# A change to a kernel

A Trainium2 kernel in raw Bass. Each change is traced through the code before it is run; then its result is given, and at the end why.

## The inputs

From the reference program:

~~~python
D_MODEL = 1024
BATCH = 1
SEQ = 1024
DEPTH = 2
DEC_BATCH = 8
DEC_SEQ = 1
PAST_LEN = 256
PAGE_SIZE = 128
N_A_LAYERS = DEPTH // 2
N_B_LAYERS = DEPTH - N_A_LAYERS
HG_HEADS = 8
HG_DK = D_MODEL // HG_HEADS
HG_DV = D_MODEL // HG_HEADS
CHUNK = 64
DA_HEADS = 4
DA_HEAD_DIM = D_MODEL // (2 * DA_HEADS)
Q_BLOCK = 128
N_BUCKETS = 32
MAX_DISTANCE = 128
D_FF = ((-(-8 * D_MODEL // 3)) + 255) // 256 * 256
EPS = 1e-6
kernel_name = 'yoco_hgrn2_diffattn_decode_step'
_drawn_inputs = setup_inputs
def setup_inputs(seed: int = 0) -> dict:
    key = jax.random.key(seed)
    ks = jax.random.split(key, 26)
    n_pages = PAST_LEN // PAGE_SIZE
    n_used = DEC_BATCH * n_pages
    n_pool = n_used + max(1, n_used // 4)
    f32 = jnp.float32
    def nrm(k, shape, scale):
        return jax.random.normal(k, shape, f32) * scale
    def gain(k, shape):
        return 1.0 + 0.02 * jax.random.normal(k, shape, f32)
    kv_shape = (n_pool, PAGE_SIZE, DA_HEADS, 2 * DA_HEAD_DIM)
    page_table = jax.random.permutation(ks[5], n_pool)[:n_used].reshape(DEC_BATCH, n_pages).astype(jnp.int32)
    return {
        'x_prompt': nrm(ks[0], (BATCH, SEQ, D_MODEL), 1.0),
        'x_sample': nrm(ks[1], (DEC_BATCH, DEC_SEQ, D_MODEL), 1.0),
        'cache_k': nrm(ks[2], kv_shape, 1.0),
        'cache_v': nrm(ks[3], kv_shape, 1.0),
        'state_hgrn': nrm(ks[4], (N_A_LAYERS, DEC_BATCH, HG_HEADS, HG_DK, HG_DV), 0.3),
        'page_table': page_table,
        'w_in_a': nrm(ks[6], (N_A_LAYERS, D_MODEL, 4 * D_MODEL), D_MODEL ** -0.5),
        'lower_bound': nrm(ks[7], (N_A_LAYERS + 1, D_MODEL), 0.1),
        'gnorm_a': gain(ks[8], (N_A_LAYERS, D_MODEL)),
        'w_out_a': nrm(ks[9], (N_A_LAYERS, D_MODEL, D_MODEL), D_MODEL ** -0.5),
        'w_q_b': nrm(ks[10], (N_B_LAYERS, D_MODEL, D_MODEL), D_MODEL ** -0.5),
        'lambda_q1': nrm(ks[11], (N_B_LAYERS, DA_HEAD_DIM), 0.1),
        'lambda_k1': nrm(ks[12], (N_B_LAYERS, DA_HEAD_DIM), 0.1),
        'lambda_q2': nrm(ks[13], (N_B_LAYERS, DA_HEAD_DIM), 0.1),
        'lambda_k2': nrm(ks[14], (N_B_LAYERS, DA_HEAD_DIM), 0.1),
        'subln_b': gain(ks[15], (N_B_LAYERS, 2 * DA_HEAD_DIM)),
        'w_out_b': nrm(ks[16], (N_B_LAYERS, D_MODEL, D_MODEL), D_MODEL ** -0.5),
        'kv_norm': gain(ks[17], (D_MODEL,)),
        'w_kv': nrm(ks[18], (D_MODEL, 2 * D_MODEL), D_MODEL ** -0.5),
        'rel_bias': nrm(ks[19], (N_BUCKETS, DA_HEADS), 0.5),
        'norm_mix': gain(ks[20], (DEPTH, D_MODEL)),
        'norm_ffn': gain(ks[21], (DEPTH, D_MODEL)),
        'w_gate_up': nrm(ks[22], (DEPTH, D_MODEL, 2 * D_FF), D_MODEL ** -0.5),
        'w_down': nrm(ks[23], (DEPTH, D_FF, D_MODEL), D_FF ** -0.5),
        'norm_final': gain(ks[24], (D_MODEL,)),
    }
def setup_inputs(seed=0):
    import zlib
    import numpy as np
    out = dict(_drawn_inputs(seed))
    spreads = {}
    factors = {'gnorm_a': 4.17,
     'lambda_q2': 64.0,
     'lambda_k2': 29.721,
     'subln_b': 28.805,
     'kv_norm': 2.875,
     'norm_ffn': 2.76,
     'norm_final': 7.886,
     'lambda_q1': 2.81}
    for name, (base, spread) in spreads.items():
        noise = np.random.default_rng([zlib.crc32(name.encode()), seed]).standard_normal(out[name].shape)
        drawn = base * np.exp(spread * noise) if base else spread * noise
        out[name] = __import__('jax').numpy.asarray(drawn.astype(out[name].dtype))
    for name, factor in factors.items():
        out[name] = (out[name] * factor).astype(out[name].dtype)
    return out
~~~

## The kernel

This version passes the check below. Parts that the changes do not touch are left out, as marked.

~~~python
import math
from contextlib import ExitStack
import numpy as np
import concourse.bass as bass
from concourse import mybir
F32 = mybir.dt.float32
F32R = mybir.dt.float32r
BF16 = mybir.dt.bfloat16
I32 = mybir.dt.int32
U16 = mybir.dt.uint16
ALU = mybir.AluOpType
ACT = mybir.ActivationFunctionType
AX = mybir.AxisListType.X
P = 128
D = 1024
C = D // P
SEQ = 1024
NB = SEQ // P
DEC = 8
T = SEQ + DEC
NT = 3
TS = T // NT
# ... lines 23 to 30 left out
EPS = 1e-6
# ... lines 32 to 51 left out
def build(nc, i, o):
    ctx = ExitStack()
    with ctx:
# ... lines 55 to 64 left out
        X = place("resid", [P, C, T])
        xh_at = cursor[0]
        XH = place("act_hi", [P, C, T], F32R)
        xl_at = cursor[0]
        XL = place("act_lo", [P, C, T], F32R)
        XH32 = at("act_hi_scratch", [P, C, T], F32, xh_at)
        XL32 = at("act_whole", [P, C, T], F32, xl_at)
# ... lines 72 to 76 left out
        RS = place("rstd", [P, T])
        ident = place("ident", [P, P])
        ones = place("ones", [P, P])
        pick = place("pick", [P, 16])
        CT = place("vectors", [P, 80])
        lbv = place("lower_bound_cols", [P, C])
        oml = place("one_minus_lb", [P, C])
        tmp8 = place("tmp8", [P, 3 * C])
        lam = place("lam", [P, 8])
        epst = place("eps_col", [P, 1])
        lnt = place("ln_table", [P, 1])
# ... lines 88 to 92 left out
        frs = place("final_rstd", [P, NB + 1])
# ... lines 94 to 99 left out
        PS = ctx.enter_context(nc.psum_tensor("ps", [P, 8, 512], F32))
        x_spill = nc.dram_tensor("x_spill", (P, C * T), F32, kind="Internal").ap()
# ... lines 102 to 122 stand in the diff
        proj_full = sem("proj_full")
        proj_free = sem("proj_free")
        ffn_down_full = sem("ffn_down_full")
# ... lines 126 to 234 left out
        xs_in = sem("xs_in")
        const_step = sem("const_step")
        consts = sem("consts")
        vec_in = sem("vec_in")
        vec_full = sem("vec_full")
        lam_full = sem("lam_full")
        ys_full = sem("ys_full")
        vec_ready = sem("vec_ready")
        vec_exp = sem("vec_exp")
        vec_step = sem("vec_step")
        chunk_in = [sem(f"chunk_in{c}") for c in range(C)]
        io_full = [sem(f"io_full{s}") for s in range(2)]
        io_copied = [sem(f"io_copied{s}") for s in range(2)]
        y_out = [sem(f"y_out{s}") for s in range(2)]
        OPENED = 1
        def vec(n):
            return CT[:, 8 * n:8 * n + 8]
        G_MIX0, G_MIX1, G_FFN0, G_FFN1, G_KV, G_FIN, G_GN, LB0, LB1 = range(9)
        SUBLN = 72
        def tile(t):
            return slice(t * TS, (t + 1) * TS)
# ... lines 256 to 269 left out
        xs = part("x_stage", [P, NB, D])
        xss = part("x_stage_sample", [DEC, D])
# ... lines 272 to 343 left out
        OR = at("o_rows", [DEC, D], F32, arena + 39936)
        RWS = [at(f"new_rows{s}", [DEC, D], F32, arena + 44032 + s * 4096) for s in range(2)]
        SQF = at("squares_b", [P, 3, SEQ], F32, arena + 52224)
        QR = at("q_rows", [DEC, D], F32, pb_at + 12288)
# ... lines 348 to 358 stand in the diff
            return NORMS.index(ph)
        def whole_before(ph):
            return C * WHOLE.index(ph)
        def hi_before(ph):
            return C * SCALINGS.index(ph)
        def groups_before(ph):
            return 2 * C * NT // 2 * PROJECTIONS.index(ph)
# ... lines 366 to 379 left out
        def rows_b(h, n):
            return () if h == 0 else (LAST_ROWS_B if h == AH - 1 else ROWS_B)[n]
        def fills(table, h, n):
# ... lines 383 to 393 stand in the diff
                sp.wait_ge(w_split, n + OPENED)
                for dst, src in parts:
                    sp.dma_start(dst, src).then_inc(w_staged, 16)
# ... lines 397 to 421 left out
            for b in range(NB):
                sp.dma_start(xs[:, b, :], x_rows[b]).then_inc(chunk_in[b], 16)
            sp.dma_start(xss[:], i["x_sample"].rearrange("b a d -> (b a) d")).then_inc(xs_in, 16)
# ... lines 425 to 455 left out
            def query(b):
                sp.dma_start(QBC[b % 2][:], bass.AP(q_rows.tensor, b * D, [[0, P], [1, D]])).then_inc(dq_in[b % 2], 16)
# ... lines 458 to 494 left out
            for b in range(NB):
                sp.wait_ge(io_copied[0], IO_BEFORE[0] + b + 1)
                sp.wait_ge(io_copied[1], IO_BEFORE[1] + b + 1)
                sp.dma_start(y_rows[b], YT[b][:]).then_inc(y_out[b % 2], 16)
            sp.wait_ge(io_copied[0], IO_BEFORE[0] + NB + 1)
# ... lines 500 to 503 left out
        def _(pool):
            pool.sem_inc(w_split, 1)
            k = [0]
            def step(ins):
                k[0] += 1
                ins.then_inc(const_step, 1)
                pool.wait_ge(const_step, k[0])
            g = nc.gpsimd
            step(g.memset(ident[:], 0.0))
# ... lines 513 to 521 stand in the diff
                step(g.memset(v, 1.0))
                step(g.affine_select(out=v, in_=v, compare_op=ALU.is_ge, fill=0.0, base=0,
                                     pattern=[[-bs, n], [0, half]], channel_multiplier=1))
                step(g.affine_select(out=v, in_=v, compare_op=ALU.is_ge, fill=0.0, base=half - 1,
                                     pattern=[[bs, n], [0, half]], channel_multiplier=-1))
            step(g.memset(dmask[:], 0.0))
            step(g.affine_select(out=dmask[:], in_=dmask[:], compare_op=ALU.not_equal, fill=1.0,
                                 base=0, pattern=[[-1, P]], channel_multiplier=1))
            step(g.memset(SA[:], 0.0))
            g.memset(stat[:], 0.0).then_inc(consts, 1)
# ... lines 532 to 537 stand in the diff
                    pool.wait_ge(norm_acc, (nth("kv") + 1) * (C - 1))
                pool.wait_ge(w_staged, n * 32 + 32)
                if gain is not None:
                    w3 = WST[:].rearrange("p (k n) -> p k n", k=C)
                    for u in range(4):
                        last = g.tensor_tensor(w3[:, 2 * u:2 * u + 2, :], w3[:, 2 * u:2 * u + 2, :],
                                               vec(gain)[:, 2 * u:2 * u + 2].unsqueeze(2).to_broadcast([P, 2, 256]), ALU.mult)
# ... lines 545 to 549 left out
                for part in parts:
                    last = g.tensor_tensor(hi[:, part], WST[:, part], ones[:, 0:1].to_broadcast([P, quarter]), ALU.mult)
# ... lines 552 to 560 left out
            def hg_decay(h):
                pool.wait_ge(hg_f_ready, h + 1)
                pool.wait_ge(s0_in, h * 16 + 16)
                g.tensor_tensor(S0[:], S0[:], F[:, SEQ:T].unsqueeze(2).to_broadcast([P, DEC, P]), ALU.mult).then_inc(hg_s0f, 1)
# ... lines 565 to 578 left out
        def _(pe):
# ... lines 580 to 592 left out
            def norm_sum(ph):
                pe.wait_ge(norm_acc, (nth(ph) + 1) * (C - 1))
                pe.matmul(PS[:, 6, :], ones[:], RS[:, 0:512], start=True, stop=True)
                pe.matmul(PS[:, 7, :], ones[:], RS[:, 512:SEQ], start=True, stop=True).then_inc(late_ss_full, 1)
            def norm_sum_sample(ph):
                pe.wait_ge(late_ln, 2 * LATE.index(ph) + 1)
                pe.matmul(PS[:, 6, 0:DEC], ones[:], RS[:, SEQ:T], start=True, stop=True).then_inc(late_ss_full, 1)
            def first_slab(ph, slot, signal, before, outs=2, sums_at=None, banks_after=None):
                wh = WH[slot][:].rearrange("p (k m n) -> p k m n", k=C, m=2)
                wl = WL[slot][:].rearrange("p (k m n) -> p k m n", k=C, m=2)
                for k in range(C):
                    pe.wait_ge(operand_split, hi_before(ph) + k + 1)
                    for m in range(outs):
                        for t in range(NT):
                            if k == 0 and banks_after:
                                pe.wait_ge(banks_after[0], banks_after[1] + 3 * m + t)
                            last = split_product(PS[:, 3 * m + t, 0:TS], wh[:, k, m, :], wl[:, k, m, :],
                                                 XH[:, k, tile(t)], XL[:, k, tile(t)], k == 0, k == C - 1)
# ... lines 611 to 615 left out
                        norm_sum(ph)
                    elif sums_at and k == sums_at + 1:
                        norm_sum_sample(ph)
# ... lines 619 to 629 stand in the diff
                    pe.wait_ge(w_split, n + 1 + OPENED)
                    if first and ph == "f0":
                        first_slab("ffn0", slot, ffn_gu_full, (proj_full, 24 + OPENED), sums_at=3, banks_after=(proj_free, 25))
                        return
                    if first:
                        pe.wait_ge(wob_free, 24)
                        pe.wait_ge(d_act, D_ACT["ss"])
                        first_slab("ffn1", slot, ffn_gu_full, None, sums_at=2)
                        return
                    for m in range(2):
                        for t in range(NT):
# ... lines 641 to 671 left out
                down(NPAIR - 1, (NPAIR - 1) % 2, (n0 + 3 * NPAIR - 1) % 2, n0 + 3 * NPAIR - 1,
                     (ffn_down_full, F * 12 + 24 * (NPAIR - 1) + OPENED))
            pe.sem_inc(ffn_down_free, 2)
# ... lines 675 to 700 stand in the diff
                group(s, m, t, t).then_inc(hg_full, 1)
                if m == 0 and t == 0:
                    retire(hg_full, idx)
# ... lines 704 to 706 left out
            def hg_norm(h):
                pe.wait_ge(hg_osq, h + 1)
                pe.wait_ge(hg_state_ready, (h + 1) * NB)
                for t in range(NT):
                    last = pe.matmul(PS[:, 5 + t, 0:TS], ones[:], RS[:, tile(t)], start=True, stop=True)
# ... lines 712 to 1033 left out
            def wob_group(w):
# ... lines 1035 to 1040 left out
                pe.wait_ge(operand_split, hi_before("wob") + C)
                if t == 2:
                    pe.wait_ge(d_dve, D_DVE["split"])
# ... lines 1044 to 1075 left out
            def fin_turn(b):
                for u in range(2):
                    if b >= 2:
                        pe.wait_ge(io_copied[u], IO_BEFORE[u] + b - 1)
                    for c in range(4):
                        last = pe.transpose(PS[:, 4 + 2 * u + b % 2, c * P:(c + 1) * P],
# ... lines 1082 to 1088 stand in the diff
                last = pe.matmul(dst, SQ[:, (C - 1) % SQN, span], ones[:, 0:1], start=False, stop=True)
            last.then_inc(fin_ss_full, 1)
            pe.wait_ge(fin_ready, C)
            for b in range(NB):
                fin_turn(b)
            for u in range(2):
                for c in range(4):
                    last = pe.transpose(PS[0:DEC, u, c * P:(c + 1) * P], XL32[:, 4 * u + c, SEQ:T], ident[:])
            last.then_inc(ys_full, 1)
        @block.scalar
        def _(act):
# ... lines 1100 to 1104 left out
                    ("lambda_k1", 75, 1), ("lambda_q2", 76, 1), ("lambda_k2", 77, 1)]
            for name, r, n in rows:
                src = bass.AP(i[name].tensor, 0, [[P, n], [1, P]])
# ... lines 1108 to 1138 stand in the diff
                a.activation(RS[:, 0:SEQ], PS[:, 6:8, :].rearrange("p u n -> p (u n)"), ACT.Ln, bias=epst[:],
                             scale=1.0 / D).then_inc(late_ln, 1)
                act.wait_ge(late_ss_full, 2 * LATE.index(ph) + 2)
                a.activation(RS[:, SEQ:T], PS[:, 6, 0:DEC], ACT.Ln, bias=epst[:], scale=1.0 / D).then_inc(late_ln, 1)
                act.wait_ge(late_ln, 2 * LATE.index(ph) + 2)
                a.activation(RS[:], RS[:], ACT.Exp, scale=-0.5).then_inc(late_rs, 1)
            def square(ph, m):
                if m >= SQN:
                    act.wait_ge(norm_acc, nth(ph) * (C - 1) + 1)
                a.activation(SQ[:, m % SQN, :], X[:, m, :], ACT.Square).then_inc(norm_sq, 1)
            def finish_projection(ph, norm_ph, gain):
                for m in range(C):
# ... lines 1151 to 1153 left out
                    a.activation(XH[:, m, :], X[:, m, :], ACT.Copy, scale=vec(gain)[:, m:m + 1]).then_inc(hi_ready, 1)
                    square(norm_ph, m)
            def finish_last():
                for m in range(C):
                    act.wait_ge(ffn_down_free, m * 3 + (2 * NPAIR * 12 + 24 * (NPAIR - 1) + 5))
                    square("fin", m)
                    a.activation(XL32[:, m, :], X[:, m, :], ACT.Copy, scale=vec(G_FIN)[:, m:m + 1]).then_inc(fin_ready, 1)
            def finish_first():
                for m in range(C):
                    act.wait_ge(ffn_down_free, m * 3 + (24 * (NPAIR - 1) + 5))
                    act.dma_start(x_spill[:, m * T:(m + 1) * T], X[:, m, :]).then_inc(x_spilled, 16)
                    a.copy(XH[:, m, :], X[:, m, :]).then_inc(hi_ready, 1)
                    square("kv", m)
            def split_hi(ph):
# ... lines 1168 to 1175 stand in the diff
                r, t = q // 3, q % 3
                if t == 0:
                    if r == 0 and h > 1:
# ... lines 1179 to 1190 left out
                a.activation(dst[:, tile(t)], PS[:, t, 0:TS], func).then_inc(hg_free, 1)
            def hg_gates(h):
                act.wait_ge(hg_free, h * 12 + 12)
                a.activation(F[:], F[:], ACT.Identity, scale=oml[:, h:h + 1], bias=lbv[:, h:h + 1]).then_inc(hg_f_ready, 1)
# ... lines 1195 to 1198 left out
                a.activation(K[h % 2][:], F[:], ACT.Identity, scale=-1.0, bias=ones[:, 0:1]).then_inc(hg_k_ready, 1)
            rs3 = RS[:].rearrange("p (t n) -> p t n", t=NT)
            def hg_rstd(h):
                act.wait_ge(hg_on_full, h + 1)
                a.activation(rs3, PS[:, 5:8, 0:TS], ACT.Ln, bias=epst[:], scale=1.0 / P).then_inc(hg_oln, 1)
                act.wait_ge(hg_oln, h + 1)
                a.activation(RS[:], RS[:], ACT.Exp, scale=-0.5).then_inc(hg_ors, 1)
# ... lines 1206 to 1208 left out
            def woa_hi(c, src):
                a.copy(XH[:, c, :], src).then_inc(hi_ready, 1)
            def hg_head(h, more):
                if not more:
                    act.wait_ge(hg_o_out, 16 * EARLY)
                    for c in range(EARLY):
                        act.dma_start(XL32[:, c, :], o_spill[:, c * T:(c + 1) * T]).then_inc(chunk_in[c], 16)
# ... lines 1216 to 1223 left out
                for u in range(2):
                    act.wait_ge(hg_vt_full, h * 2 + u + 1)
                    a.copy(VT[:, 4 * u:4 * u + 4, :], PS[:, 5 + u, :].rearrange("p (b n) -> p b n", b=4)).then_inc(hg_vt_ready, 1)
# ... lines 1227 to 1232 left out
                if not more:
                    for c in range(EARLY):
                        act.wait_ge(chunk_in[c], 32)
                        woa_hi(c, XL32[:, c, :])
                    act.wait_ge(hg_o_out, 16 * (EARLY + 1))
                    act.dma_start(XL32[:, EARLY, :], o_spill[:, EARLY * T:(EARLY + 1) * T]).then_inc(chunk_in[EARLY], 16)
# ... lines 1239 to 1241 left out
                for u in range(2):
                    act.wait_ge(hg_kst_full, h * 2 + u + 1)
                    a.copy(HKT[:, 4 * u:4 * u + 4, :], PS[:, 5 + u, :].rearrange("p (b n) -> p b n", b=4)).then_inc(hg_kst_ready, 1)
# ... lines 1245 to 1336 left out
            def at_exps(i):
                n = i % NB
                act.wait_ge(at_max, i + 1)
                for e in range(2):
                    last = a.activation(PB[:, i % 2 + e, 0:(n + 1) * P], PB[:, i % 2 + e, 0:(n + 1) * P], ACT.Exp,
                                        bias=stat[:, i % 2, e:e + 1], accum_out=stat[:, i % 2, 2 + e:3 + e])
# ... lines 1343 to 1351 left out
            def at_square(i):
# ... lines 1353 to 1355 left out
                a.activation(OSQ[:].rearrange("p (c n) -> p c n", c=2), QA[:, 2 * h:2 * h + 2, n * P:(n + 1) * P], ACT.Square,
                             scale=1.0 / 16, accum_out=ms[:, n:n + 1]).then_inc(at_ms, 1)
# ... lines 1358 to 1432 left out
            a.copy(DB[:], PS[0:64, 4, 0:PAST + 1]).then_inc(d_act, 1)
# ... lines 1434 to 1436 left out
            for c in (6, 7):
                a.copy(XH[:, c, EARLY_ROWS * P:SEQ], QA[:, c, EARLY_ROWS * P:SEQ]).then_inc(late_hi, 1)
            act.wait_ge(d_dve, D_DVE["max"])
            a.activation(DLG[:], DLG[:], ACT.Exp, bias=DST[:, 0:1], accum_out=DST[:, 1:2]).then_inc(d_act, 1)
# ... lines 1441 to 1444 left out
            a.copy(DAN[:], PS[:, 6, 0:64]).then_inc(d_act, 1)
            for s in range(2):
                act.wait_ge(new_turned, s + 1)
                a.copy(RWS[s][:].rearrange("p (u n) -> p u n", u=2), PS[0:DEC, 5:7, :]).then_inc(new_rows, 1)
            act.wait_ge(pv_full, DEC)
            a.copy(OR[:].rearrange("p (u n) -> p u n", u=2), PS[0:DEC, 3:5, :]).then_inc(d_act, 1)
            act.wait_ge(d_dve, D_DVE["o"])
            a.activation(DSQ[:], DO[:], ACT.Square).then_inc(d_act, 1)
            act.wait_ge(d_pe, D_PE["ss_full"])
            a.copy(DSQ[:].rearrange("p c b -> p (c b)"), PS[:, 3, 0:64]).then_inc(d_act, 1)
            act.wait_ge(d_dve, D_DVE["ss_sum"])
            a.activation(DRS[:], DRS[:], ACT.Ln, bias=epst[:], scale=1.0 / 256).then_inc(d_act, 1)
            act.wait_ge(d_act, D_ACT["rstd"])
            a.activation(DRS[:], DRS[:], ACT.Exp, scale=-0.5).then_inc(d_act, 1)
            act.wait_ge(d_dve, D_DVE["scaled"])
            a.copy(XH[:, :, SEQ:T], DG[:]).then_inc(d_act, 1)
# ... lines 1461 to 1464 left out
            for j in range(C):
                act.wait_ge(wob_free, 16 + j + 1)
                if j > 3:
                    act.wait_ge(norm_acc, nth("ffn1") * (C - 1) + j - 3)
                dst = SQF[:, (j - 1) % 3, :] if j else PS[:, 6:8, :].rearrange("p u n -> p (u n)")
                a.activation(dst, X[:, (j + 4) % C, 0:SEQ], ACT.Square).then_inc(norm_sq, 1)
            a.activation(SQS[:], X[:, :, SEQ:T], ACT.Square).then_inc(d_act, 1)
            for m in range(C):
                a.activation(XH[:, m, :], X[:, m, :], ACT.Copy, scale=vec(G_FFN1)[:, m:m + 1]).then_inc(hi_ready, 1)
# ... lines 1474 to 1479 left out
            a.activation(frs[0:DEC, NB:NB + 1], PS[0:DEC, 3, NB:NB + 1], ACT.Ln, bias=epst[0:DEC, :], scale=1.0 / D).then_inc(fin_ln, 1)
            act.wait_ge(fin_ln, 1)
            a.activation(frs[:, 0:NB], frs[:, 0:NB], ACT.Exp, scale=-0.5)
            a.activation(frs[0:DEC, NB:NB + 1], frs[0:DEC, NB:NB + 1], ACT.Exp, scale=-0.5).then_inc(fin_rs, 1)
            act.wait_ge(fin_rs, 1)
            for b in range(NB):
                act.wait_ge(io_full[0], IO_BEFORE[0] + b + 1)
                a.activation(YT[b][:, 0:512], PS[:, 4 + b % 2, :], ACT.Copy, scale=frs[:, b:b + 1]).then_inc(io_copied[0], 1)
            act.wait_ge(ys_full, 1)
            a.activation(YS[:], PS[0:DEC, 0:2, :].rearrange("p u n -> p (u n)"), ACT.Copy, scale=frs[0:DEC, NB:NB + 1]).then_inc(io_copied[0], 1)
        @block.vector
        def _(dve):
            v = nc.vector
            for signal in (at_logits, at_ot, pg_scored):
                dve.sem_inc(signal, 1)
            k = [0]
            def step(ins):
# ... lines 1497 to 1502 stand in the diff
            v.tensor_tensor(lam[:, 7:8], CT[:, 76:77], CT[:, 77:78], ALU.mult).then_inc(vec_ready, 1)
            step(v.tensor_scalar(lam[:, 4:6], CT[:, SUBLN:SUBLN + 2], 1.0 - LAM_INIT, None, ALU.mult))
# ... lines 1505 to 1548 stand in the diff
                v.tensor_tensor(XL[:, c, :], src, XH[:, c, :], ALU.subtract).then_inc(operand_split, 1)
            def out_add(first, count, full, free):
                for g in range(first, first + count):
                    m, t = g // 3, g % 3
                    dve.wait_ge(full, g + 1)
                    v.tensor_tensor(X[:, m, tile(t)], X[:, m, tile(t)], PS[:, t, 0:TS], ALU.add).then_inc(free, 1)
            def operand_rest(norm_ph, gain, m):
                dve.wait_ge(hi_ready, hi_before(norm_ph) + m + 1)
                v.scalar_tensor_tensor(out=XL[:, m, :], in0=X[:, m, :], scalar=vec(gain)[:, m:m + 1], in1=XH[:, m, :],
                                       op0=ALU.mult, op1=ALU.subtract).then_inc(operand_split, 1)
            def finish_projection(ph, norm_ph, gain):
                base = groups_before(ph)
                for m in range(C):
                    for t in range(NT):
                        q = NT * m + t
                        dve.wait_ge(proj_full, base + q + 1 + OPENED)
                        v.tensor_tensor(X[:, m, tile(t)], X[:, m, tile(t)], PS[:, q % 6, 0:TS], ALU.add).then_inc(proj_free, 1)
                    if 1 <= m < EARLY:
                        operand_rest(norm_ph, gain, m - 1)
                    if m in (3, 5):
                        sum_square(norm_ph, m // 2)
                for m in range(EARLY - 1, C):
# ... lines 1571 to 1577 stand in the diff
                                       op0=ALU.mult, op1=ALU.mult).then_inc(hg_on, 1)
            def hg_pairs(ap, l):
                return ap.rearrange("p (n u m) -> p n u m", u=2, m=LEVELS[l] // 2)
            def hg_totals(h, l):
                fine = TOT[l] if l else F
                n = SEQ >> (l + 1)
                pair = fine[:, 0:2 * n].rearrange("p (n u) -> p n u", u=2)
# ... lines 1585 to 1587 left out
                v.tensor_tensor(TOT[l + 1][:], pair[:, :, 0], pair[:, :, 1], ALU.mult).then_inc(hg_tot, 1)
            def hg_spread(h, l):
                half, n = LEVELS[l] // 2, SEQ // LEVELS[l]
                fine = TOT[l] if l else F
                tot = fine[:, 0:2 * n].rearrange("p (n u) -> p n u", u=2)
                q, k = hg_pairs(Q[h % 2][:, 0:SEQ], l)[:, :, 1, :], hg_pairs(K[h % 2][:, 0:SEQ], l)[:, :, 0, :]
# ... lines 1594 to 1597 left out
                v.tensor_tensor(k, k, tot[:, :, 1:2].to_broadcast([P, n, half]), ALU.mult).then_inc(hg_spread_done, 1)
# ... lines 1599 to 1605 left out
            def hg_sample(h, b):
                dve.wait_ge(hg_vb_full, h + 1)
                dve.wait_ge(hg_s0f, h + 1)
                v.scalar_tensor_tensor(out=S0[:, b, :], in0=PS[:, 5 + b // 4, (b % 4) * P:(b % 4 + 1) * P],
                                       scalar=K[h % 2][:, SEQ + b:SEQ + b + 1], in1=S0[:, b, :], op0=ALU.mult,
                                       op1=ALU.add).then_inc(hg_s1_ready, 1)
            def hg_state(h, c):
                kv = PS[:, 5 + c // 4, (c % 4) * P:(c % 4 + 1) * P]
                if c == 0:
# ... lines 1615 to 1617 left out
                    v.tensor_copy(ST[:, 0, :], kv).then_inc(hg_state_ready, 1)
                else:
                    dve.wait_ge(hg_tot, (h + 1) * NL)
                    dve.wait_ge(hg_state_ready, h * NB + c)
                    v.scalar_tensor_tensor(out=ST[:, c, :], in0=ST[:, c - 1, :], scalar=TOT[NL][:, c:c + 1], in1=kv,
                                           op0=ALU.mult, op1=ALU.add).then_inc(hg_state_ready, 1)
# ... lines 1624 to 1627 left out
            def hg_head(h, last=False):
# ... lines 1629 to 1631 left out
                v.tensor_tensor(Q[h % 2][:, 0:SEQ], Q[h % 2][:, 0:SEQ], F[:, 0:SEQ], ALU.mult).then_inc(hg_qp_ready, 1)
# ... lines 1633 to 1870 left out
            def wob_add(w):
# ... lines 1872 to 1874 left out
                dve.wait_ge(chunk_in[m], 48 if m < C - 1 else 32)
                v.tensor_tensor(X[:, m, cols], X[:, m, cols], PS[:, w % 3, 0:cols.stop - cols.start], ALU.add).then_inc(wob_free, 1)
# ... lines 1877 to 1879 left out
            dve.wait_ge(d_act, D_ACT["bias"])
            step(v.scalar_tensor_tensor(out=DLG[:], in0=PS[0:64, 3, 0:PAST + 1], scalar=SCALE, in1=DB[:],
                                        op0=ALU.mult, op1=ALU.add))
            v.tensor_reduce(DST[:, 0:1], DLG[:], AX, ALU.max, negate=True).then_inc(d_dve, 1)
# ... lines 1884 to 1887 left out
            v.tensor_scalar(DDG[:], ident[0:64, 0:64], DLG[:, PAST:PAST + 1], None, ALU.mult).then_inc(d_dve, 1)
            wob_add(0)
            for c in (6, 7):
                dve.wait_ge(late_hi, c - 5)
                v.tensor_tensor(XL[:, c, EARLY_ROWS * P:SEQ], QA[:, c, EARLY_ROWS * P:SEQ], XH[:, c, EARLY_ROWS * P:SEQ],
                                ALU.subtract).then_inc(late_split, 1)
# ... lines 1894 to 1896 left out
            v.tensor_tensor(DANS[:], DAN[:, 0:32], DAN[:, 32:64], ALU.add).then_inc(d_dve, 1)
# ... lines 1898 to 1908 left out
            v.tensor_tensor(DO[:].rearrange("p c b -> p (c b)"), DT1[:].rearrange("p c b -> p (c b)"), PS[:, 7, 0:64],
                            ALU.add).then_inc(d_dve, 1)
            wob_add(12)
            dve.wait_ge(d_act, D_ACT["ss"])
            v.tensor_tensor(DRS[:], rows(DSQ[:], 0), rows(DSQ[:], 1), ALU.add).then_inc(d_dve, 1)
            wob_add(13)
            dve.wait_ge(d_act, D_ACT["rstd"] + 1)
            for c in range(2):
                last = v.scalar_tensor_tensor(out=rows(DG[:], c), in0=rows(DO[:], c), scalar=lam[:, 4 + c:5 + c],
                                              in1=DRS[:], op0=ALU.mult, op1=ALU.mult)
            last.then_inc(d_dve, 1)
            dve.wait_ge(d_act, D_ACT["hi"])
            v.tensor_tensor(XL[:, :, SEQ:T], DG[:], XH[:, :, SEQ:T], ALU.subtract).then_inc(d_dve, 1)
            wob_add(14)
# ... lines 1923 to 1929 stand in the diff
                wob_add(16 + j)
                if j > 1:
                    sum_prompt(j - 1)
            dve.wait_ge(d_act, D_ACT["squares"])
            v.tensor_reduce(RS[:, SEQ:T], SQS[:].rearrange("p c b -> p b c"), AX, ALU.add)
            sum_prompt(C - 1)
            for m in range(C):
                operand_rest("ffn1", G_FFN1, m)
            dve.wait_ge(late_rs, LATE.index("ffn1") + 1)
            ffn("f1")
            dve.wait_ge(fin_rs, 1)
            for b in range(NB):
                dve.wait_ge(io_full[1], IO_BEFORE[1] + b + 1)
                v.tensor_scalar(YT[b][:, 512:1024], PS[:, 6 + b % 2, :], frs[:, b:b + 1], None, ALU.mult).then_inc(io_copied[1], 1)
# ... lines 1944 to 1951 left out
def kernel(**inputs):
# ... lines 1953 to 1955 left out
    arrays, ins, outs = {}, {}, {}
    for name in _INS:
        arrays[f"in_{name}"] = a = np.ascontiguousarray(inputs[name])
        ins[name] = nc.dram_tensor(f"in_{name}", a.shape, mybir.dt.from_np(a.dtype), kind="ExternalInput").ap()
    arrays["in_distance_onehots"] = a = distance_onehots()
    ins["distance_onehots"] = nc.dram_tensor("in_distance_onehots", a.shape, F32, kind="ExternalInput").ap()
    for name, shape in _OUTS:
        outs[name] = nc.dram_tensor(f"out_{name}", shape, F32, kind="ExternalOutput").ap()
# ... lines 1964 to 1966 left out
~~~

## The check

Each version is built for the chip and then run in the instruction-level simulator with its race detector on. The run must end, and the outputs must be finite and agree with the reference within bounds. A version can fail by a data race, a semaphore race, a deadlock, NaN or inf, wrong values, a read of memory that it has not written, or a refusal by the build. The simulator fills memory that was never written with NaN and refuses most reads of bytes that still belong to an earlier tile. The race detector takes semaphore waits and drains, with what follows from them, as order. Queue order serves between TensorE's matmuls and transposes, except in the row-tile case below; on another engine it does not order a compute instruction's write after an earlier compute instruction's read, whatever the distance. It also counts as data races, when nothing orders them, two engines on one PSUM bank and 32-partition quadrant, reads included; two matmuls from different row tiles of one tiling mode into one bank and quadrant; and two Pool instructions in which different Q7 cores both read or both write the same 16 partitions, the cores being counted from each operand's start partition. A wait on an engine's compute instruction covers its earlier compute instructions. Most reads of SBUF or PSUM bytes last written under another tensor's name are refused, padding included.

## Change 1, to the kernel above

~~~diff
--- before.py
+++ after.py
@@ -102,21 +102,21 @@
         o_spill = nc.dram_tensor("o_spill", (P, C * T), F32, kind="Internal").ap()
         q_rows = nc.dram_tensor("q_sample_rows", (DEC, D), F32, kind="Internal").ap()
         dist_rows = nc.dram_tensor("dist_rows", (AH, 384), F32, kind="Internal").ap()
-        IO_BEFORE = (NB + 1, NB)
+        IO_BEFORE = (NB + 1, 0)
         def sem(name):
             return ctx.enter_context(nc.semaphore(name))
         w_hi = sem("w_hi")
         w_scaled = sem("w_scaled")
-        phase_done = sem("phase_done")
         w_split = sem("w_split")
         w_staged = sem("w_staged")
         w_used = sem("w_used")
+        x_squared = sem("x_squared")
+        x_diag = sem("x_diag")
+        lb_ready = sem("lb_ready")
         norm_ss_full = sem("norm_ss_full")
         operand_split = sem("operand_split")
         whole_ready = sem("whole_ready")
         norm_sq = sem("norm_sq")
-        norm_ln = sem("norm_ln")
-        norm_rs = sem("norm_rs")
         hi_ready = sem("hi_ready")
         x_spilled = sem("x_spilled")
         norm_acc = sem("norm_acc")
@@ -348,11 +348,9 @@
         YT = [at(f"y_rows{b}", [P, D], F32, arena + b * D * 4) for b in range(NB)]
         YS = at("y_rows_sample", [DEC, D], F32, arena + NB * D * 4)
         block = ctx.enter_context(nc.Block())
-        PHASES = ["loaded"]
-        NORMS = ["mix0", "ffn0", "kv", "ffn1", "fin"]
+        NORMS = ["ffn0", "kv", "ffn1", "fin"]
         SCALINGS = ["mix0", "woa", "ffn0", "kv", "wob", "ffn1"]
         WHOLE = ["mix0"]
-        OLD = ["mix0"]
         LATE = ["ffn0", "kv", "ffn1"]
         PROJECTIONS = ["woa"]
         def nth(ph):
@@ -383,11 +381,6 @@
             return [12 * h + r for r in table[n] if 12 * h + r < 12 * AH]
         def block_span(b):
             return slice(b * P, T if b == NB - 1 else (b + 1) * P)
-        def phases_through(name):
-            return 3 * (PHASES.index(name) + 1)
-        def barrier(eng, name):
-            eng.drain().then_inc(phase_done, 1)
-            eng.wait_ge(phase_done, phases_through(name))
         @block.sync
         def _(sp):
             def slab(n, parts):
@@ -513,9 +506,9 @@
             step(g.affine_select(out=ident[:], in_=ident[:], compare_op=ALU.not_equal, fill=1.0, base=0,
                                  pattern=[[-1, P]], channel_multiplier=1))
             step(g.memset(ones[:], 1.0))
+            g.memset(epst[:], EPS).then_inc(consts, 1)
             step(g.memset(pick[:], 0.0))
             step(g.memset(pick[:, 7:8], 1.0))
-            step(g.memset(epst[:], EPS))
             for l, bs in enumerate(LEVELS):
                 half, n = bs // 2, P // bs
                 v = lmask[l][:].rearrange("p (n h) -> p n h", h=half)
@@ -532,6 +525,8 @@
             def split(n, cols=SLAB, gain=None):
                 s = n % 2
                 hi, lo = (WHX[n - S_WOB - 4], WLX[n - S_WOB - 4]) if S_WOB + 4 <= n < S_F1 else (WH[s], WL[s])
+                if n == 1:
+                    pool.wait_ge(operand_split, C)
                 if n in (S_F0 + 1, S_Q + 1, S_F1 + 1):
                     pool.wait_ge(operand_split, hi_before("ffn0" if n < S_Q else "kv" if n < S_F1 else "ffn1") + C)
                 if n == S_Q + 1:
@@ -619,11 +614,6 @@
             def retire(signal, done):
                 pe.wait_ge(signal, done)
                 pe.sem_inc(w_used, 1)
-            def norm(ph, squares):
-                pe.wait_ge(norm_acc, (nth(ph) + 1) * (C - 1))
-                for t in range(NT):
-                    last = pe.matmul(PS[:, t, 0:TS], ones[:], squares[:, 0, tile(t)], start=True, stop=True)
-                last.then_inc(norm_ss_full, 1)
             def ffn(ph, n0):
                 F = 0 if ph == "f0" else 2 * NPAIR
                 def gate_up(c, slot, n, downs, first=False):
@@ -675,26 +665,29 @@
             pe.sem_inc(proj_free, 6)
             pe.sem_inc(w_used, 1)
             pe.wait_ge(consts, 1)
+            for b in range(NB):
+                pe.wait_ge(chunk_in[b], 16)
+                if b > 2:
+                    pe.wait_ge(io_copied[0], b - 2)
+                for c in range(C):
+                    last = pe.transpose(PS[:, 2 * (b % 3) + c // 4, c % 4 * P:(c % 4 + 1) * P], xs[:, b, c * P:(c + 1) * P], ident[:])
+                last.then_inc(io_full[0], 1)
             pe.wait_ge(vec_in, 16 * 11)
             pe.transpose(PS[:, 7, 0:78], RS[0:78, 0:P], ident[0:78, 0:78]).then_inc(vec_full, 1)
-            for b in range(NB):
-                pe.wait_ge(chunk_in[b], 16)
-                for u in range(2):
-                    q = 2 * b + u
-                    if b:
-                        pe.wait_ge(io_copied[u], b)
-                    for c in range(4):
-                        last = pe.transpose(PS[:, q % 2, c * P:(c + 1) * P], xs[:, b, (4 * u + c) * P:(4 * u + c + 1) * P], ident[:])
-                    last.then_inc(io_full[u], 1)
             pe.wait_ge(xs_in, 16)
-            pe.wait_ge(io_copied[0], NB)
+            pe.wait_ge(io_copied[0], 6)
             for c in range(C):
-                last = pe.transpose(PS[:, 0, c * DEC:(c + 1) * DEC], xss[:, c * P:(c + 1) * P], ident[0:DEC, 0:DEC])
+                last = pe.transpose(PS[:, 4, c * DEC:(c + 1) * DEC], xss[:, c * P:(c + 1) * P], ident[0:DEC, 0:DEC])
             last.then_inc(io_full[0], 1)
             pe.wait_ge(vec_ready, 1)
-            pe.matmul(PS[:, 6, 0:2], ones[:], lam[:, 6:8], start=True, stop=True).then_inc(lam_full, 1)
-            barrier(pe, "loaded")
-            norm("mix0", XL32)
+            pe.matmul(PS[:, 5, 0:2], ones[:], lam[:, 6:8], start=True, stop=True).then_inc(lam_full, 1)
+            for b in range(NB):
+                pe.wait_ge(x_diag, b + 1)
+                pe.matmul(PS[:, 6 + b // 4, b % 4 * P:(b % 4 + 1) * P], ones[:], XL32[:, C - 1, b * P:(b + 1) * P],
+                          start=True, stop=True)
+            pe.wait_ge(x_diag, NB + 1)
+            pe.matmul(PS[:, 4, 0:DEC], ones[0:DEC, :], XL32[0:DEC, C - 1, SEQ:T], start=True, stop=True).then_inc(norm_ss_full, 1)
+            pe.wait_ge(consts, 2)
             def hg_group(n_slab, s, m, t, idx):
                 pe.wait_ge(w_split, n_slab + 1 + OPENED)
                 pe.wait_ge(hg_free, idx + 1)
@@ -1082,7 +1075,7 @@
                                             XL32[:, 4 * u + c, b * P:(b + 1) * P], ident[:])
                     last.then_inc(io_full[u], 1)
             pe.wait_ge(norm_acc, (nth("fin") + 1) * (C - 1) - 1)
-            pe.wait_ge(norm_sq, NB + 4 * C)
+            pe.wait_ge(norm_sq, 4 * C)
             for b in range(NB + 1):
                 dst, span = PS[0:P if b < NB else DEC, 3, b:b + 1], slice(b * P, min(T, (b + 1) * P))
                 pe.matmul(dst, RS[:, span], ones[:, 0:1], start=True, stop=False)
@@ -1108,31 +1101,24 @@
                 act.dma_start(RS[r:r + n, 0:P], src).then_inc(vec_in, 16)
             act.dma_start(PT[:], bass.AP(i["page_table"].tensor, 0, [[DEC * NPG, 1], [1, DEC * NPG]])).then_inc(pt_in, 16)
             act.dma_start(c31[:], bass.AP(i["rel_bias"].tensor, (NBUCKET - 1) * AH, [[0, P], [1, AH]])).then_inc(c31_in, 16)
-            def square_block(b):
-                act.wait_ge(io_copied[0], b + 1 + (b == NB - 1))
-                act.wait_ge(io_copied[1], b + 1)
-                a.activation(XH32[:, :, block_span(b)], X[:, :, block_span(b)], ACT.Square).then_inc(norm_sq, 1)
+            act.wait_ge(consts, 1)
+            a.activation(lnt[:], epst[:], ACT.Ln)
             for b in range(NB):
-                act.wait_ge(io_full[0], b + 1)
-                a.copy(X[:, 0:4, b * P:(b + 1) * P], PS[:, 0, :].rearrange("p (c n) -> p c n", c=4)).then_inc(io_copied[0], 1)
-                if b:
-                    square_block(b - 1)
-            act.wait_ge(io_full[0], NB + 1)
-            a.copy(X[:, :, SEQ:T], PS[:, 0, 0:64].rearrange("p (c n) -> p c n", c=C)).then_inc(io_copied[0], 1)
-            square_block(NB - 1)
+                act.wait_ge(chunk_in[b], 16)
+                a.activation(XH32[:, b, 0:SEQ], xs[:, b, :], ACT.Square, accum_out=frs[:, b:b + 1]).then_inc(x_squared, 1)
+            act.wait_ge(xs_in, 16)
+            a.activation(XL32[0:DEC, 0, 0:SEQ], xss[:], ACT.Square, accum_out=frs[0:DEC, NB:NB + 1]).then_inc(x_squared, 1)
+            act.wait_ge(x_squared, NB + 1)
+            a.activation(frs[:, 0:NB], frs[:, 0:NB], ACT.Ln, bias=epst[:], scale=1.0 / D)
+            a.activation(frs[0:DEC, NB:NB + 1], frs[0:DEC, NB:NB + 1], ACT.Ln, bias=epst[0:DEC, :], scale=1.0 / D).then_inc(x_squared, 1)
+            act.wait_ge(x_squared, NB + 2)
+            a.activation(frs[:, 0:NB], frs[:, 0:NB], ACT.Exp, scale=-0.5)
+            a.activation(frs[0:DEC, NB:NB + 1], frs[0:DEC, NB:NB + 1], ACT.Exp, scale=-0.5).then_inc(x_squared, 1)
             act.wait_ge(vec_ready, 2)
             a.activation(tmp8[:, 0:8], tmp8[:, 0:8], ACT.Exp)
             a.activation(tmp8[:, 16:24], tmp8[:, 16:24], ACT.Exp).then_inc(vec_exp, 1)
             act.wait_ge(lam_full, 1)
-            a.activation(lam[:, 0:2], PS[:, 6, 0:2], ACT.Exp).then_inc(vec_exp, 1)
-            barrier(act, "loaded")
-            def norm(ph):
-                a.activation(lnt[:], epst[:], ACT.Ln)
-                act.wait_ge(norm_ss_full, OLD.index(ph) + 1)
-                rs3 = RS[:].rearrange("p (t n) -> p t n", t=NT)
-                a.activation(rs3, PS[:, 0:NT, 0:TS], ACT.Ln, bias=epst[:], scale=1.0 / D).then_inc(norm_ln, 1)
-                act.wait_ge(norm_ln, OLD.index(ph) + 1)
-                a.activation(RS[:], RS[:], ACT.Exp, scale=-0.5).then_inc(norm_rs, 1)
+            a.activation(lam[:, 0:2], PS[:, 5, 0:2], ACT.Exp).then_inc(vec_exp, 1)
             def late_norm(ph):
                 a.activation(lnt[:], epst[:], ACT.Ln)
                 act.wait_ge(late_ss_full, 2 * LATE.index(ph) + 1)
@@ -1168,8 +1154,9 @@
                 for c in range(C):
                     act.wait_ge(whole_ready, whole_before(ph) + c + 1)
                     a.copy(XH[:, c, :], XL32[:, c, :]).then_inc(hi_ready, 1)
-            norm("mix0")
             split_hi("mix0")
+            act.wait_ge(consts, 2)
+            act.wait_ge(lb_ready, 1)
             state_in = i["state_hgrn"][0].rearrange("b h k v -> h k b v")
             state_out = o["new_state_sample"][0].rearrange("b h k v -> h k b v")
             def hg_evacuate(h, q):
@@ -1497,6 +1484,11 @@
                 k[0] += 1
                 ins.then_inc(vec_step, 1)
                 dve.wait_ge(vec_step, k[0])
+            for b in range(NB):
+                dve.wait_ge(io_full[0], b + 1)
+                pair = 2 * (b % 3)
+                v.tensor_copy(X[:, :, b * P:(b + 1) * P],
+                              PS[:, pair:pair + 2, :].rearrange("p u (c n) -> p (u c) n", n=P)).then_inc(io_copied[0], 1)
             dve.wait_ge(vec_full, 1)
             step(v.tensor_copy(CT[:, 0:78], PS[:, 7, 0:78]))
             v.tensor_tensor(lam[:, 6:7], CT[:, 74:75], CT[:, 75:76], ALU.mult)
@@ -1505,44 +1497,40 @@
             step(v.tensor_tensor(tmp8[:, 8:16], vec(LB0), vec(LB1), ALU.max))
             v.tensor_tensor(tmp8[:, 0:8], vec(LB0), tmp8[:, 8:16], ALU.subtract)
             v.tensor_tensor(tmp8[:, 16:24], vec(LB1), tmp8[:, 8:16], ALU.subtract).then_inc(vec_ready, 1)
-            def sum_block(b):
-                dve.wait_ge(norm_sq, b + 1)
-                ins = v.tensor_reduce(XL32[:, 0, block_span(b)], XH32[:, :, block_span(b)].rearrange("p c n -> p n c"), AX, ALU.add)
-                if b:
-                    ins.then_inc(norm_acc, 1)
+            dve.wait_ge(io_full[0], NB + 1)
+            v.tensor_copy(X[:, :, SEQ:T], PS[:, 4, 0:64].rearrange("p (c n) -> p c n", c=C)).then_inc(io_copied[0], 1)
+            dve.wait_ge(x_squared, NB + 3)
             for b in range(NB):
-                dve.wait_ge(io_full[1], b + 1)
-                v.tensor_copy(X[:, 4:8, b * P:(b + 1) * P], PS[:, 1, :].rearrange("p (c n) -> p c n", c=4)).then_inc(io_copied[1], 1)
-                if b > 1:
-                    sum_block(b - 2)
-            sum_block(NB - 2)
-            sum_block(NB - 1)
+                v.tensor_scalar(XL32[:, C - 1, b * P:(b + 1) * P], ident[:], frs[:, b:b + 1], None, ALU.mult).then_inc(x_diag, 1)
+            v.tensor_scalar(XL32[0:DEC, C - 1, SEQ:T], ident[0:DEC, 0:DEC], frs[0:DEC, NB:NB + 1], None, ALU.mult).then_inc(x_diag, 1)
+            dve.wait_ge(io_copied[0], NB + 1)
+            dve.wait_ge(norm_ss_full, 1)
+            step(v.tensor_tensor(XL32[:, :, SEQ:T], X[:, :, SEQ:T], vec(G_MIX0).unsqueeze(2).to_broadcast([P, C, DEC]), ALU.mult))
+            step(v.tensor_tensor(XL32[:, :, SEQ:T], XL32[:, :, SEQ:T], PS[:, 4, 0:DEC].unsqueeze(1).to_broadcast([P, C, DEC]),
+                                 ALU.mult))
+            factor = PS[:, 6:8, :].rearrange("p u n -> p (u n)")
+            def mix_rest(c):
+                dve.wait_ge(hi_ready, c + 1)
+                v.tensor_tensor(XL[:, c, :], XL32[:, c, :], XH[:, c, :], ALU.subtract).then_inc(operand_split, 1)
+            for c in range(C):
+                v.scalar_tensor_tensor(out=XL32[:, c, 0:SEQ], in0=factor, scalar=vec(G_MIX0)[:, c:c + 1], in1=X[:, c, 0:SEQ],
+                                       op0=ALU.mult, op1=ALU.mult).then_inc(whole_ready, 1)
+                if c:
+                    mix_rest(c - 1)
+            mix_rest(C - 1)
             dve.wait_ge(vec_exp, 1)
             step(v.tensor_tensor(tmp8[:, 8:16], tmp8[:, 0:8], tmp8[:, 16:24], ALU.add))
             step(v.reciprocal(tmp8[:, 8:16], tmp8[:, 8:16]))
             step(v.tensor_tensor(lbv[:], tmp8[:, 0:8], tmp8[:, 8:16], ALU.mult))
-            step(v.tensor_scalar(oml[:], lbv[:], -1.0, 1.0, ALU.mult, ALU.add))
+            v.tensor_scalar(oml[:], lbv[:], -1.0, 1.0, ALU.mult, ALU.add).then_inc(lb_ready, 1)
             dve.wait_ge(vec_exp, 2)
             step(v.tensor_tensor(lam[:, 2:3], lam[:, 0:1], lam[:, 1:2], ALU.subtract))
             step(v.tensor_scalar(lam[:, 3:4], lam[:, 2:3], -1.0, -LAM_INIT, ALU.mult, ALU.add))
-            barrier(dve, "loaded")
-            def scale_split(ph, gain, split=True):
-                def rest(c):
-                    dve.wait_ge(hi_ready, hi_before(ph) + c + 1)
-                    v.tensor_tensor(XL[:, c, :], XL32[:, c, :], XH[:, c, :], ALU.subtract).then_inc(operand_split, 1)
-                for c in range(C):
-                    v.scalar_tensor_tensor(out=XL32[:, c, :], in0=X[:, c, :], scalar=vec(gain)[:, c:c + 1], in1=RS[:],
-                                           op0=ALU.mult, op1=ALU.mult).then_inc(whole_ready, 1)
-                    if c and split:
-                        rest(c - 1)
-                if split:
-                    rest(C - 1)
-            def norm(ph, gain, split=True):
-                dve.wait_ge(norm_rs, OLD.index(ph) + 1)
-                scale_split(ph, gain, split)
+            dve.wait_ge(consts, 2)
             def sum_square(ph, c):
-                dve.wait_ge(norm_sq, NB + (nth(ph) - 1) * C + c + 1)
-                dve.wait_ge(norm_acc, nth(ph) * (C - 1) + c - 1)
+                dve.wait_ge(norm_sq, nth(ph) * C + c + 1)
+                if nth(ph) or c > 1:
+                    dve.wait_ge(norm_acc, nth(ph) * (C - 1) + c - 1)
                 v.tensor_tensor(RS[:], SQ[:, 0, :] if c == 1 else RS[:], SQ[:, c % SQN, :], ALU.add).then_inc(norm_acc, 1)
             def out_rest(ph, c, src):
                 dve.wait_ge(hi_ready, hi_before(ph) + c + 1)
@@ -1571,7 +1559,6 @@
                     operand_rest(norm_ph, gain, m)
                 for m in range(3, C):
                     sum_square(norm_ph, m)
-            norm("mix0", G_MIX0)
             def hg_norm(h):
                 dve.wait_ge(hg_ors, h + 1)
                 v.scalar_tensor_tensor(out=O[:], in0=O[:], scalar=vec(G_GN)[:, h:h + 1], in1=RS[:],
@@ -1923,7 +1910,7 @@
             wob_add(15)
             total = PS[:, 6:8, :].rearrange("p u n -> p (u n)")
             def sum_prompt(c):
-                dve.wait_ge(norm_sq, NB + (nth("ffn1") - 1) * C + c + 1)
+                dve.wait_ge(norm_sq, nth("ffn1") * C + c + 1)
                 dve.wait_ge(norm_acc, nth("ffn1") * (C - 1) + c - 1)
                 v.tensor_tensor(total if c + 1 < C else RS[:, 0:SEQ], total, SQF[:, (c - 1) % 3, :], ALU.add).then_inc(norm_acc, 1)
             for j in range(C):
~~~

### Trace

1. The hunks in order.
- `IO_BEFORE` becomes (9, 0). `phase_done`, `norm_ln` and `norm_rs` go; `x_squared`, `x_diag` and `lb_ready` arrive.
- `NORMS` loses "mix0", so `nth` drops by one. The barrier helpers go.
- Pool: the `epst` memset moves up and increments `consts`; `split` with n == 1 waits on `operand_split`.
- PE: `norm` goes. Transposes use bank pairs 0-1, 2-3 and 4-5; the sample uses bank 4, lambda bank 5, diagonal products banks 6 and 7, then bank 4 again. `consts` 2 is awaited.
- PE tail: `norm_sq` is awaited at `4 * C`.
- ACT: block copies and squares become squares of `xs`/`xss` into `XH32`/`XL32` with sums in `frs`, then Ln and Exp. It also awaits `consts` 2 and `lb_ready`.
- DVE: all X copies, diagonals in `XL32[:, C - 1]`, and scaling from PSUM. `sum_square` and `sum_prompt` counts shift.

2. Do the I/O counts agree? DVE increments `io_copied[0]` 8 times, then once for the sample: 9. PE increments `io_full[0]` 8 + 1 = 9. Nothing at the start touches index 1, so 0 fits. In `fin_turn`, u = 1 and b = 2 wait for 0 + 2 - 1 = 1, the first final copy. These counts close.

3. Are the transposes ordered against the copies? Blocks 0, 1 and 2 fill pairs 0-1, 2-3 and 4-5. Block 3 waits `io_copied[0]` >= 1, so block 0 has left pair 0-1. Block 7 waits for 5, so block 4 has left pair 2-3. The sample waits for 6, so block 5 has left bank 4; lambda in bank 5 follows the same wait. DVE may still be on pairs 0-1 and 2-3, which are other banks. `"p u (c n) -> p (u c) n"` merges strides 512 and 4 x 128, giving [P, 8, 128], like its destination. There is one PSUM input. No collision.

4. Is there a cycle at the start? DVE copies eight blocks, which need only PE and the loads. PE then does the vector transpose into bank 7; DVE copies it after `vec_full` and posts `vec_ready` 1 and 2. PE does the sample after `xs_in`, and lambda after `vec_ready` 1. ACT needs only `consts` 1 and loads to reach `x_squared` 9 + 1 + 1 = 11 = NB + 3, which DVE awaits before its diagonals. PE awaits `x_diag` 1 to 9 and posts `norm_ss_full`; DVE proceeds. ACT passes `vec_ready` 2 and `lam_full`, then enters `split_hi`. DVE posts `whole_ready` for c before `mix_rest(c - 1)` waits `hi_ready` c. The lower-bound work waits `vec_exp` 1, issued by ACT before `split_hi`. Pool's n == 1 wait for 8 depends on nothing Pool does after its constants. No cycle.

5. Do constants exist before use? `ident` and `ones` are followed by Pool's wait in `step`, so `consts` 1 covers them. The `epst` memset carries that increment. It has no step of its own, but the next instructions touch `pick`. The second increment is on `stat`, after many stepped instructions, so a wait for 1 is met by `epst` alone. DVE reads `ident` without its own wait, but after `io_full[0]` from PE, which had waited. The masks are guarded by the three waits for 2.

6. Are the sums of squares right and ordered? `xs[:, b, :]` has a token per partition, so `accum_out=frs[:, b:b + 1]` is that token's sum over 1024. Every column read is written: 0 to 7 on all partitions, column 8 on 0:8. ACT waits `x_squared` 9 before Ln, 10 before Exp; DVE waits 11. Each wait covers the preceding paired instruction. The affine form gives sum / D + eps. This closes on values and on same-engine read-after-write.

7. Does the diagonal product give the factor? `XL32[:, 7, b*P:...]` is ident times `frs`, and ones.T times it places token j's rstd in column j of every partition. Columns of banks 6 and 7 flatten to 1024 in token order. Later `start=True` matmuls in bank 6 clear bits, not data, as the Trainium skill says on the PSUM page, so earlier columns survive. The sample uses K = 8 into bank 4 columns 0:8. Bank 7's CT copy and bank 4's sample copy precede the DVE diagonals, which PE awaits. ACT's read of bank 5 touches no other bank.

8. Is scratch overwritten early? `XL32[0:DEC, 0, 0:SEQ]`, ACT's sample squares, is rewritten by DVE after `x_squared` 11. Diagonal columns, the sample one included, are rewritten after `norm_ss_full`, whose increment is on the last matmul. The `XH32` squares precede ACT's `XH` copies, with ACT's own `x_squared` wait between. The sample scaling is two steps, each waited on. `mix_rest` reads `XL32` and writes `XL` at the same elements after `hi_ready`, which follows `whole_ready`; later operands are read under `XL`. X is read after `io_copied[0]` 9. RS rows 0:78 are transposed before `vec_full`, and ACT and DVE pass that point before later RS use.

9. `factor` is the only PSUM input of `scalar_tensor_tensor`; X is in SBUF and the gain is a column of CT written by a stepped copy. Legal. `mix_rest` posts 8 `operand_split` in all, matching `hi_before`.

10. Can PE enter the heads too early? `group(s, m, t, t)` names banks 0 to 2, and all X copies out of them are done before `x_diag`. The lines in `hg_group` that await the operand are left out. Banks 5 to 7 are reused by later head work; once PE has seen `operand_split` 8, DVE's factor reads are finished, and ACT's lambda read precedes `hi_ready`.

11. Do the shifted counts hold? "mix0" gave 7 `norm_acc` and 8 `norm_sq`; both vanish. For "ffn0", c = 1 needs no accumulator wait, and c = 2 waits for 1. `square("ffn0", m)` waits for 1 once m reaches SQN. "ffn1" counts `norm_sq` from 16, after "ffn0" and "kv". The four phases total 32 = `4 * C`. `NORMS.index` serves the remaining waits alike.

12. Are `lbv` and `oml` safe without the barrier? The `oml` write increments `lb_ready`, covering the stepped `lbv`; ACT waits before `hg_gates`. Lambda's last two writes are stepped on DVE, and later readers follow DVE signals.

13. Does anything overwrite `xs` while ACT reads it? ACT is a new reader of the arena. ACT's own head writes follow its waits, DVE's follow `x_squared`, and Pool's `hg_decay` follows `hg_f_ready`. The wait before the state load, and whether `S0` shares those bytes, are left out. Likewise any surviving use of a removed name would be in unprinted lines.

14. Weighing: no fault is found. The riskiest new access is the diagonal in `XL32[:, C - 1]`, read by PE and overwritten by DVE; `dve.wait_ge(norm_ss_full, 1)` closes it. The residual doubt is an unseen overwrite of `xs` while ACT still squares it. The forecast is a pass.

Verdict before the run: it passes the check (chance of passing: 82 in 100).

### Result

The version passed the check. It also gave the right result on a Trainium2 chip.

## Why change 1 passed

A near version failed with a data race:

~~~text
RaceCondition: Single-core race (core 0)
WRITE(act_hi_scratch_52) without proper synchronization with prior op WRITE(act_hi_scratch_52) which is Activation instruction #15, but this WRITE is only synchronized with Activation instructions through #0.
Prior Instruction I-21313 : ACT Activation wait:S[chunk_in0]>=16 out=[dt.float32@act_hi_scratch_52_set:[[8256, 128], [1, 1024]], dt.float32@final_rstd_75_set:[[9, 128], [1, 1]]] in=[dt.float32@x_stage_80_set:[[8192, 128], [1, 1024]], 0, 1, 0] func=ActivationFunctionType.Square  update:S[x_squared]++1
[cut]
~~~

From that version to this one:

~~~diff
--- before.py
+++ after.py
@@ -1108,5 +1108,5 @@
                 a.activation(XH32[:, b, 0:SEQ], xs[:, b, :], ACT.Square, accum_out=frs[:, b:b + 1]).then_inc(x_squared, 1)
             act.wait_ge(xs_in, 16)
-            a.activation(XH32[0:DEC, 0, 0:SEQ], xss[:], ACT.Square, accum_out=frs[0:DEC, NB:NB + 1]).then_inc(x_squared, 1)
+            a.activation(XL32[0:DEC, 0, 0:SEQ], xss[:], ACT.Square, accum_out=frs[0:DEC, NB:NB + 1]).then_inc(x_squared, 1)
             act.wait_ge(x_squared, NB + 1)
             a.activation(frs[:, 0:NB], frs[:, 0:NB], ACT.Ln, bias=epst[:], scale=1.0 / D)
~~~

The easiest place to break is the scratch output of the squares, which nothing reads; only the `accum_out` sums in `frs` matter. `for b in range(NB):` fills `XH32[:, b, 0:SEQ]`, one row of `XH32` for each of 8 blocks, so all 8 rows are taken and the ninth square, of `xss`, has no free row.

The near version put it in `XH32[0:DEC, 0, 0:SEQ]`, on top of block 0's output in partitions 0 to 7. The message shows that pair: the prior op I-21313 is the Square waiting on `chunk_in0`, writing 1024 elements of `act_hi_scratch` in each of 128 partitions. The later write is the sample square: its line is the only one that differs, and the blocks' squares lie in separate rows. Between the two, ACT waits only on `chunk_in` and `xs_in`, which order it behind loads, not behind its own earlier write. The message fits the rule: one ACT write over the same bytes as another needs a semaphore wait or an explicit drain, and queue position is not counted.

Here the line writes `XL32[0:DEC, 0, 0:SEQ]`, bytes no earlier ACT square touches. DVE rewrites that row only after `dve.wait_ge(x_squared, NB + 3)`, that is 11, and its diagonals, which also follow that wait, lie in row `C - 1`. ACT's later `XH` copies over the `XH32` rows come after its own `act.wait_ge(x_squared, NB + 1)`, which is 9. Whether the near version would go wrong on a chip was not run.

The trace in hindsight. The forecast was right. Step 8 came closest to deciding it: it placed the sample squares in `XL32`, found DVE's rewrite behind `x_squared` 11, and put ACT's `x_squared` wait before the `XH` copies. It did not compare the nine square outputs with each other, where the near version failed, and step 14 ranked the diagonal in `XL32[:, C - 1]` as riskiest instead. One sentence of step 10 is off: the lines of `hg_group` before `group(s, m, t, t)` are all printed, and they wait only on `w_split` and `hg_free`, so the wait for the operand is not among left-out lines there and must stand elsewhere. Step 10 partly, and step 13 on `xs` and `S0`, rested on left-out lines; the clean run settles both doubts for the race detector.

To carry over. When a change adds throwaway outputs for instructions that only need `accum_out`, check every pair of those outputs for shared bytes, same-engine pairs included: here eight blocks filled all eight rows and the ninth needed another buffer, a wait on the engine's own semaphore or an explicit drain.
